# Start-up phase reworked: conditioning vector loaded on its own, remaining parameter vectors deferred into scheduled steps, early modulation blocks resized and reordered

A Trainium2 kernel in Tile, reviewed for correctness before it was run.

## The reference

~~~python
import jax, jax.numpy as jnp
from jax import lax
import numpy as np
D_MODEL = 1024
BATCH = 1
SEQ = 128
DEPTH = 1
DEC_BATCH = 1
DEC_SEQ = 1024
PAST_LEN = 128
GRID_W = 64
H_A = 4
DK_A = 128
DV_A = 128
D_A = H_A * DV_A
CONV_K = 5
CHUNK_A = 64
H_B = 4
DK_B = 64
DV_B = 128
D_B = H_B * DV_B
CHUNK_B = 128
ROPE_BASE = 10000.0
D_MIX = D_A + D_B
D_IN = 3 * D_A + D_A + 2 * H_A + 2 * H_A + 2 * H_B * DK_B + D_B + D_B
D_FF = 4 * D_MODEL
ALPHA = (2.0 * DEPTH) ** 0.25
BETA_DN = (8.0 * DEPTH) ** -0.25
kernel_name = "hybrid_deltanet_retention_dit_step"
def layer_norm(x, w=None, b=None, eps=1e-6):
    xf = x.astype(jnp.float32)
    mu = jnp.mean(xf, -1, keepdims=True)
    var = jnp.mean(jnp.square(xf - mu), -1, keepdims=True)
    y = (xf - mu) * lax.rsqrt(var + eps)
    if w is not None:
        y = y * w.astype(jnp.float32) + b.astype(jnp.float32)
    return y.astype(x.dtype)
def l2norm(x, eps=1e-6):
    return x * lax.rsqrt(jnp.sum(jnp.square(x), -1, keepdims=True) + eps)
def heads(t, n):
    return t.reshape(t.shape[0], t.shape[1], n, -1).transpose(0, 2, 1, 3)
def merge_heads(t):
    b, n, s, d = t.shape
    return t.transpose(0, 2, 1, 3).reshape(b, s, n * d)
def flip_t(t):
    return jnp.flip(t, axis=2)
def short_conv(x, w):
    T = x.shape[1]
    pad = (CONV_K - 1) // 2
    xp = jnp.pad(x, ((0, 0), (pad, CONV_K - 1 - pad), (0, 0)))
    y = sum(xp[:, k:k + T] * w[k] for k in range(CONV_K))
    return jax.nn.silu(y)
def axial_rope(x):
    T = x.shape[2]
    rows = T // GRID_W
    r = jnp.repeat(jnp.arange(rows, dtype=jnp.float32), GRID_W)
    col = jnp.tile(jnp.arange(GRID_W, dtype=jnp.float32), rows)
    nf = DK_B // 4
    inv = ROPE_BASE ** (-jnp.arange(nf, dtype=jnp.float32) / nf)
    ang = jnp.concatenate([r[:, None] * inv, col[:, None] * inv], -1)
    cos, sin = jnp.cos(ang), jnp.sin(ang)
    x1, x2 = jnp.split(x, 2, axis=-1)
    return jnp.concatenate([x1 * cos - x2 * sin, x1 * sin + x2 * cos], -1)
def gated_delta_chunked(q, k, v, g, beta, s0):
    Bt, H, T, DK = q.shape
    DV = v.shape[-1]
    C = CHUNK_A
    N = T // C
    qc = q.reshape(Bt, H, N, C, DK)
    kc = k.reshape(Bt, H, N, C, DK)
    vc = v.reshape(Bt, H, N, C, DV)
    gc = jnp.cumsum(g.reshape(Bt, H, N, C), -1)
    bc = beta.reshape(Bt, H, N, C)
    tri = jnp.tril(jnp.ones((C, C), bool))
    strict = jnp.tril(jnp.ones((C, C), bool), -1)
    diff = gc[..., :, None] - gc[..., None, :]
    L = jnp.where(tri, jnp.exp(jnp.where(tri, diff, 0.0)), 0.0)
    kb = kc * bc[..., None]
    M = jnp.where(strict, jnp.einsum('bhnid,bhnjd->bhnij', kb, kc) * L, 0.0)
    A = M + jnp.eye(C, dtype=M.dtype)
    rhs = jnp.concatenate([vc * bc[..., None], kb * jnp.exp(gc)[..., None]], -1)
    sol = lax.linalg.triangular_solve(A, rhs, left_side=True, lower=True, unit_diagonal=True)
    u, w = sol[..., :DV], sol[..., DV:]
    qk = jnp.where(tri, jnp.einsum('bhnid,bhnjd->bhnij', qc, kc) * L, 0.0)
    q_dec = qc * jnp.exp(gc)[..., None]
    k_dec = kc * jnp.exp(gc[..., -1:] - gc)[..., None]
    g_last = jnp.exp(gc[..., -1])
    def step(S, xs):
        u_i, w_i, qk_i, qd_i, kd_i, gl_i = xs
        v_new = u_i - jnp.einsum('bhcd,bhde->bhce', w_i, S)
        o = jnp.einsum('bhcd,bhde->bhce', qd_i, S) + jnp.einsum('bhij,bhje->bhie', qk_i, v_new)
        S = S * gl_i[..., None, None] + jnp.einsum('bhcd,bhce->bhde', kd_i, v_new)
        return S, o
    xs = (jnp.moveaxis(u, 2, 0), jnp.moveaxis(w, 2, 0), jnp.moveaxis(qk, 2, 0),
          jnp.moveaxis(q_dec, 2, 0), jnp.moveaxis(k_dec, 2, 0), jnp.moveaxis(g_last, 2, 0))
    s_final, o = lax.scan(step, s0, xs)
    o = jnp.moveaxis(o, 0, 2).reshape(Bt, H, T, DV)
    return o, s_final
def retention_log_decay():
    return jnp.log1p(-jnp.exp2(-5.0 - jnp.arange(H_B, dtype=jnp.float32)))
def retention_chunked(q, k, v, log_gamma, s0):
    Bt, H, T, DK = q.shape
    DV = v.shape[-1]
    C = CHUNK_B
    N = T // C
    pos = jnp.arange(C, dtype=jnp.float32)
    diff = pos[:, None] - pos[None, :]
    d_mask = jnp.where(diff >= 0, jnp.exp(log_gamma[:, None, None] * jnp.maximum(diff, 0.0)), 0.0)
    xi = jnp.exp(log_gamma[:, None] * (pos + 1.0))
    zeta = jnp.exp(log_gamma[:, None] * (C - 1.0 - pos))
    g_chunk = jnp.exp(log_gamma * C)
    qc = q.reshape(Bt, H, N, C, DK)
    kc = k.reshape(Bt, H, N, C, DK)
    vc = v.reshape(Bt, H, N, C, DV)
    scores = jnp.einsum('bhnid,bhnjd->bhnij', qc, kc) * d_mask[:, None]
    inner = jnp.einsum('bhnij,bhnje->bhnie', scores, vc)
    ds = jnp.einsum('bhncd,bhnce->bhnde', kc * zeta[:, None, :, None], vc)
    def step(s, ds_n):
        return s * g_chunk[:, None, None] + ds_n, s
    s_final, s_prev = lax.scan(step, s0, jnp.moveaxis(ds, 2, 0))
    s_prev = jnp.moveaxis(s_prev, 0, 2)
    cross = jnp.einsum('bhncd,bhnde->bhnce', qc * xi[:, None, :, None], s_prev)
    return (inner + cross).reshape(Bt, H, T, DV), s_final
def mixer(h, s_delta0, s_ret0, use_rope, w_in, conv_w, a_log, dt_bias, norm_a_w, gn_w, gn_b, w_o):
    Bt, T, _ = h.shape
    f32 = jnp.float32
    p = jnp.einsum('btd,de->bte', h, w_in).astype(f32)
    sizes = (3 * D_A, D_A, 2 * H_A, 2 * H_A, H_B * DK_B, H_B * DK_B, D_B, D_B)
    split_pts = np.cumsum(sizes)[:-1].tolist()
    qkv_a, gate_a, alpha_raw, beta_raw, q_b, k_b, v_b, gate_b = jnp.split(p, split_pts, axis=-1)
    qkv_a = short_conv(qkv_a, conv_w.astype(f32))
    qa, ka, va = jnp.split(qkv_a, 3, axis=-1)
    qa = l2norm(heads(qa, H_A)) * (DK_A ** -0.5)
    ka = l2norm(heads(ka, H_A))
    va = heads(va, H_A)
    g_log = -jnp.exp(a_log.astype(f32)) * jax.nn.softplus(alpha_raw.reshape(Bt, T, 2, H_A) + dt_bias.astype(f32))
    g_log = g_log.transpose(2, 0, 3, 1)
    beta = jax.nn.sigmoid(beta_raw.reshape(Bt, T, 2, H_A)).transpose(2, 0, 3, 1)
    sd0 = s_delta0.astype(f32)
    o_f, sd_f = gated_delta_chunked(qa, ka, va, g_log[0], beta[0], sd0[:, 0])
    o_bw, sd_b = gated_delta_chunked(flip_t(qa), flip_t(ka), flip_t(va), flip_t(g_log[1]), flip_t(beta[1]), sd0[:, 1])
    o_a = o_f + flip_t(o_bw)
    o_a = o_a * lax.rsqrt(jnp.mean(jnp.square(o_a), -1, keepdims=True) + 1e-6) * norm_a_w.astype(f32)
    o_a = merge_heads(o_a) * jax.nn.silu(gate_a)
    qb = heads(q_b, H_B) * (DK_B ** -0.5)
    kb = heads(k_b, H_B)
    vb = heads(v_b, H_B)
    if use_rope:
        qb = axial_rope(qb)
        kb = axial_rope(kb)
    lg = retention_log_decay()
    sr0 = s_ret0.astype(f32)
    r_f, sr_f = retention_chunked(qb, kb, vb, lg, sr0[:, 0])
    r_bw, sr_b = retention_chunked(flip_t(qb), flip_t(kb), flip_t(vb), lg[::-1], sr0[:, 1])
    o_r = r_f + flip_t(r_bw)
    o_r = merge_heads(layer_norm(o_r, eps=1e-5)) * gn_w.astype(f32) + gn_b.astype(f32)
    o_r = o_r * jax.nn.silu(gate_b)
    y = jnp.einsum('bte,ed->btd', jnp.concatenate([o_a, o_r], -1), w_o.astype(f32)).astype(h.dtype)
    return y, jnp.stack([sd_f, sd_b], 1), jnp.stack([sr_f, sr_b], 1)
def trunk(x, cond, s_delta, s_ret, use_rope, w_mod, b_mod, w_in, conv_w, a_log, dt_bias, norm_a_w,
          gn_w, gn_b, w_o, ln1_w, ln1_b, w_ff1, b_ff1, w_ff2, b_ff2, ln2_w, ln2_b):
    new_sd, new_sr = [], []
    for l in range(DEPTH):
        mod = jnp.einsum('bd,de->be', jax.nn.silu(cond), w_mod[l]) + b_mod[l]
        sh1, sc1, g1, sh2, sc2, g2 = jnp.split(mod[:, None, :], 6, axis=-1)
        h = layer_norm(x) * (1.0 + sc1) + sh1
        y, sd, sr = mixer(h, s_delta[:, l], s_ret[:, l], use_rope, w_in[l], conv_w[l], a_log[l], dt_bias[l],
                          norm_a_w[l], gn_w[l], gn_b[l], w_o[l])
        x = layer_norm(ALPHA * x + g1 * y, ln1_w[l], ln1_b[l])
        h = layer_norm(x) * (1.0 + sc2) + sh2
        f = jnp.einsum('btf,fd->btd', jnp.square(jax.nn.relu(jnp.einsum('btd,df->btf', h, w_ff1[l]) + b_ff1[l])),
                       w_ff2[l]) + b_ff2[l]
        x = layer_norm(ALPHA * x + g2 * f, ln2_w[l], ln2_b[l])
        new_sd.append(sd)
        new_sr.append(sr)
    return x, jnp.stack(new_sd, 1), jnp.stack(new_sr, 1)
def setup_inputs(seed: int = 0) -> dict:
    key = jax.random.key(seed)
    ks = jax.random.split(key, 24)
    nrm = jax.random.normal
    f32 = jnp.float32
    dt = jnp.exp(jax.random.uniform(ks[9], (DEPTH, 2, H_A), f32, np.log(1e-3), np.log(1e-1)))
    return {
        "x_prompt": nrm(ks[0], (BATCH, SEQ, D_MODEL), f32),
        "x_sample": nrm(ks[1], (DEC_BATCH, DEC_SEQ, D_MODEL), f32),
        "c": nrm(ks[2], (DEC_BATCH, D_MODEL), f32),
        "state_delta": 0.1 * nrm(ks[3], (DEC_BATCH, DEPTH, 2, H_A, DK_A, DV_A), f32),
        "state_ret": 0.5 * nrm(ks[4], (DEC_BATCH, DEPTH, 2, H_B, DK_B, DV_B), f32),
        "c_ctx": nrm(ks[5], (D_MODEL,), f32),
        "w_mod": 0.5 * D_MODEL ** -0.5 * nrm(ks[6], (DEPTH, D_MODEL, 6 * D_MODEL), f32),
        "b_mod": 0.02 * nrm(ks[7], (DEPTH, 6 * D_MODEL), f32),
        "w_in": D_MODEL ** -0.5 * nrm(ks[8], (DEPTH, D_MODEL, D_IN), f32),
        "conv_w": CONV_K ** -0.5 * nrm(ks[10], (DEPTH, CONV_K, 3 * D_A), f32),
        "a_log": jnp.log(jax.random.uniform(ks[11], (DEPTH, 2, H_A), f32, 1.0, 16.0)),
        "dt_bias": dt + jnp.log(-jnp.expm1(-dt)),
        "norm_a_w": 1.0 + 0.02 * nrm(ks[12], (DEPTH, DV_A), f32),
        "gn_w": 1.0 + 0.02 * nrm(ks[13], (DEPTH, D_B), f32),
        "gn_b": 0.02 * nrm(ks[14], (DEPTH, D_B), f32),
        "w_o": BETA_DN * D_MIX ** -0.5 * nrm(ks[15], (DEPTH, D_MIX, D_MODEL), f32),
        "ln1_w": 1.0 + 0.02 * nrm(ks[16], (DEPTH, D_MODEL), f32),
        "ln1_b": 0.02 * nrm(ks[17], (DEPTH, D_MODEL), f32),
        "w_ff1": D_MODEL ** -0.5 * nrm(ks[18], (DEPTH, D_MODEL, D_FF), f32),
        "b_ff1": 0.02 * nrm(ks[19], (DEPTH, D_FF), f32),
        "w_ff2": BETA_DN * D_FF ** -0.5 * nrm(ks[20], (DEPTH, D_FF, D_MODEL), f32),
        "b_ff2": 0.02 * nrm(ks[21], (DEPTH, D_MODEL), f32),
        "ln2_w": 1.0 + 0.02 * nrm(ks[22], (DEPTH, D_MODEL), f32),
        "ln2_b": 0.02 * nrm(ks[23], (DEPTH, D_MODEL), f32),
    }
def reference(x_prompt, x_sample, c, state_delta, state_ret, c_ctx, w_mod, b_mod, w_in, conv_w, a_log, dt_bias,
              norm_a_w, gn_w, gn_b, w_o, ln1_w, ln1_b, w_ff1, b_ff1, w_ff2, b_ff2, ln2_w, ln2_b):
    weights = (w_mod, b_mod, w_in, conv_w, a_log, dt_bias, norm_a_w, gn_w, gn_b, w_o,
               ln1_w, ln1_b, w_ff1, b_ff1, w_ff2, b_ff2, ln2_w, ln2_b)
    bp = x_prompt.shape[0]
    zero_sd = jnp.zeros((bp, DEPTH, 2, H_A, DK_A, DV_A), jnp.float32)
    zero_sr = jnp.zeros((bp, DEPTH, 2, H_B, DK_B, DV_B), jnp.float32)
    y_prompt, new_state_delta, new_state_ret = trunk(x_prompt, c_ctx[None, :], zero_sd, zero_sr, False, *weights)
    y_sample, _, _ = trunk(x_sample, c, state_delta, state_ret, True, *weights)
    return (y_prompt, y_sample, new_state_delta.astype(x_prompt.dtype), new_state_ret.astype(x_prompt.dtype))
_first_inputs = setup_inputs
def setup_inputs(seed=0):
    import zlib
    import numpy as np
    out = dict(_first_inputs(seed))
    spreads = {}
    factors = {'state_delta': 8.0,
     'state_ret': 8.0,
     'norm_a_w': 51.506,
     'gn_w': 50.507,
     'gn_b': 52.417,
     'ln1_w': 8.019,
     'ln1_b': 8.161,
     'b_ff1': 32.527,
     'b_ff2': 27.728,
     'ln2_w': 7.985,
     'ln2_b': 8.218}
    for name, (base, spread) in spreads.items():
        noise = np.random.default_rng([zlib.crc32(name.encode()), seed]).standard_normal(out[name].shape)
        drawn = base * np.exp(spread * noise) if base else spread * noise
        out[name] = __import__('jax').numpy.asarray(drawn.astype(out[name].dtype))
    for name, factor in factors.items():
        out[name] = (out[name] * factor).astype(out[name].dtype)
    return out
_narrow_inputs = setup_inputs
def setup_inputs(seed=0):
    out = dict(_narrow_inputs(seed))
    wider = {'norm_a_w': 4.65,
     'gn_w': 4.57,
     'gn_b': 4.61,
     'ln1_w': 3.13,
     'ln1_b': 3.18,
     'b_ff2': 3.17,
     'ln2_w': 3.17,
     'ln2_b': 3.18}
    for name, times in wider.items():
        mean = out[name].mean()
        out[name] = (mean + times * (out[name] - mean)).astype(out[name].dtype)
    return out
_drawn_inputs = setup_inputs
def setup_inputs(seed=0):
    import zlib
    import numpy as np
    out = dict(_drawn_inputs(seed))
    spreads = {}
    factors = {}
    for name, (base, spread) in spreads.items():
        noise = np.random.default_rng([zlib.crc32(name.encode()), seed]).standard_normal(out[name].shape)
        drawn = base * np.exp(spread * noise) if base else spread * noise
        out[name] = __import__('jax').numpy.asarray(drawn.astype(out[name].dtype))
    for name, factor in factors.items():
        out[name] = (out[name] * factor).astype(out[name].dtype)
    return out
~~~

## The kernel before

This version passed the check below.

Parts that the change does not touch are left out, as marked.

~~~python
from contextlib import ExitStack
import numpy as np
import concourse.bass as bass
import concourse.tile as tile
from concourse import mybir
from concourse._compat import with_exitstack
F32 = mybir.dt.float32
F32R = mybir.dt.float32r
AF = mybir.ActivationFunctionType
ALU = mybir.AluOpType
PSUM = bass.MemoryType.PSUM
DRAM = bass.MemoryType.DRAM
AX = mybir.AxisListType
D = 1024
NT = 1152
NCH = 9
DFF = 4096
ALPHA = 2.0 ** 0.25
FIN = "F0 S0 F1 F2 N0 H0^2500 F3 S2^150 S1^400 S3^150 N1 N2 F4^400 F5 H2^50 N3^150 F6 S4^6000 E3 F7 B6 F8 N4^1000 S5^6000 N5^6000 E1 E5^2500 B7 N6^150 N7^400 E6^150 E4^400 B8^50 E7^50 H8^150"
EB = 512
STA = "x0^150 x4^1000 m2 x1^1000 x5^150 x3^50 x2^400 x6^1000 m0^50 l1 x7^50 l0^50 l2^50 x8 l3^150 l4 m3 l5 m1^1000 g01 g00 l7^1000 l6^400 l8 g02 g03 g10 g21 g12^2500 g22^2500 g11^150 g20^1000 g14^400 g13^150 g23 g06^400 g27 g17 g05^2500 g24^6000 g26^50 g15^2500 g25^150 g04 g07^50 g16^150"
RET = "V2 K0 Q0^150 Z0 V0 S0 O0 V1^400 S1^2500 D^150 N0^150 T0 O1^1000 M1 Q1 N1^2500 T1 K1 Z1^50 M2^1000 M3^50 S2 M0^50 O2^2500 V3^150 N2 S3 T2 O3^1000 N3^1000 T3^50"
DEL = "P0 i0 v0^1000 P1^50 m0^2500 G1 i1 G5 v1^150 b0 s0 P2 G6 b1^50 n0 t0^6000 m1 i2^150 v2 s1 P3 i3 n1 b2^1000 t1^2500 m2 G7 v3 s2^50 G0^150 G4 b3^2500 G2 m3 W^1000 n2 t2^150 s3^400 G3^50 n3^400 O^150 R0 t3^50 R1^1000 R2 R3 R4 R5"
OPS = "L0 M0 L1^1000 L2^400 L3^1000 M1 A0^400 A1 M2 B0^150 A2 L4^400 B1 M3 C0 M4 A3 L5 L6^50 B2 C1 M5 L7 L8 A4 M6 B3 C3 M7 C2 A5 B4 A6^400 B5 A7 M8 C4 C5 B6"
FFS = "F11 F01 A8 B7 B8^2500 F12 F02 C7 F21 C6^150 C8^6000 F22"
NEG = -1.0e30
C_ID, C_TF, C_TB, C_ONE, C_MASK, C_DR, C_XI, C_ZETA, C_GAM, C_SEL, C_AB, C_END = (
    0, 128, 256, 384, 512, 768, 1280, 1792, 1800, 1804, 1806, 1822,
)
def shape_constants():
    i = np.arange(128)
    pack = np.zeros((128, C_END), np.float64)
    pack[:, C_ID:C_ID + 128] = np.eye(128)
    pack[:, C_TF:C_TF + 128] = i[:, None] <= i[None, :]
    pack[:, C_TB:C_TB + 128] = i[:, None] >= i[None, :]
    pack[:, C_ONE:C_ONE + 128] = 1.0
    pack[:, C_MASK:C_MASK + 128] = np.where(i[:, None] <= i[None, :], 0.0, NEG)
    pack[:, C_MASK + 128:C_MASK + 256] = np.where(i[:, None] >= i[None, :], 0.0, NEG)
    lg = np.log1p(-np.exp2(np.float32(-5.0) - np.arange(4, dtype=np.float32))).astype(np.float32).astype(np.float64)
    for h in range(4):
        lf, lb = lg[h], lg[3 - h]
        d = i[None, :] - i[:, None]
        m = np.where(d >= 0, np.exp(lf * np.maximum(d, 0)), 0.0)
        m = m + np.where(d <= 0, np.exp(lb * np.maximum(-d, 0)), 0.0)
        pack[:, C_DR + h * 128:C_DR + (h + 1) * 128] = 0.125 * m
        pack[:64, C_XI + h * 128:C_XI + (h + 1) * 128] = 0.125 * np.exp(lf * (i[None, :] + 1.0))
        pack[64:, C_XI + h * 128:C_XI + (h + 1) * 128] = 0.125 * np.exp(lb * (128.0 - i[None, :]))
        pack[:, C_ZETA + 2 * h] = np.exp(lf * (127.0 - i))
        pack[:, C_ZETA + 2 * h + 1] = np.exp(lb * i)
        pack[:64, C_GAM + h] = np.exp(lf * 128.0)
        pack[64:, C_GAM + h] = np.exp(lb * 128.0)
    for g in range(4):
        for c in range(2):
            pack[32 * g + c, C_SEL + c] = 1.0
        for c in range(16):
            pack[32 * g + c, C_AB + c] = 1.0
    t = np.arange(1024)
    inv = (10000.0 ** (-np.arange(16, dtype=np.float32) / np.float32(16))).astype(np.float32)
    ang = np.concatenate(
        [(t // 64).astype(np.float32)[:, None] * inv, (t % 64).astype(np.float32)[:, None] * inv], -1
    ).astype(np.float32).astype(np.float64)
    cos, sin = np.cos(ang).T, np.sin(ang).T
    rope = np.zeros((128, 2, 1024))
    for b in range(4):
        rope[32 * b:32 * b + 32, 0] = cos
        rope[32 * b:32 * b + 32, 1] = sin if b % 2 else -sin
    return pack.astype(np.float32), rope.reshape(128, 2048).astype(np.float32)
@with_exitstack
def layer_kernel(ctx: ExitStack, tc: tile.TileContext, A, O):
    nc = tc.nc
    V, S, G, T = nc.vector, nc.scalar, nc.gpsimd, nc.tensor
    def dma(out, in_):
        nc.sync.dma_start(out=out, in_=in_)
    xp, xs = A["x_prompt"][0], A["x_sample"][0]
    yp, ys = O[0][0], O[1][0]
    w_mod, w_in, w_o = A["w_mod"][0], A["w_in"][0], A["w_o"][0]
    w_ff1, w_ff2 = A["w_ff1"][0], A["w_ff2"][0]
    sdelta, sret = A["state_delta"][0, 0], A["state_ret"][0, 0]
    nsd, nsr = O[2][0, 0], O[3][0, 0]
    cpack, crope = A["c_pack"], A["c_rope"]
    def xrow(t):
        return xp if t == 0 else xs[(t - 1) * 128:t * 128]
    def yrow(t):
        return yp if t == 0 else ys[(t - 1) * 128:t * 128]
    cpool = ctx.enter_context(tc.tile_pool(name="cpool", bufs=1))
    dram = ctx.enter_context(tc.tile_pool(name="dram", bufs=1, space=DRAM))
    hpool = ctx.enter_context(tc.tile_pool(name="hpool", bufs=1))
    wpool = ctx.enter_context(tc.tile_pool(name="wpool", bufs=1))
    psum = ctx.enter_context(tc.tile_pool(name="psum", bufs=1, space=PSUM))
    banks = dict(mm=2, s=3, c0=1, c1=1, co=1)
    turns = dict(mm=["mm"], s=["s"])
    def pt(tag):
        return psum.tile([128, 512], F32, tag=tag, name=tag, bufs=banks[tag])
    def pmm():
        turns["mm"].append(turns["mm"].pop(0))
        return pt(turns["mm"][-1])
    def pss():
        turns["s"].append(turns["s"].pop(0))
        return pt(turns["s"][-1])
    GD = dram.tile([4, 1024], F32, name="GD")
    GR = dram.tile([72, 128], F32, name="GR")
    OT = dram.tile([1024, NT], F32, name="OT")
    GT = dram.tile([1024, NT], F32, name="GT")
    X1 = dram.tile([NT, 1024], F32, name="X1")
    ident = cpool.tile([128, 128], F32, name="ident")
    dma(ident, cpack[:, C_ID:C_ID + 128])
    sel = cpool.tile([128, 2], F32, name="sel")
    dma(sel, cpack[:, C_SEL:C_SEL + 2])
    vec1 = cpool.tile([128, 73], F32, name="vec1")
    vec2 = cpool.tile([128, 92], F32, name="vec2")
    modT = cpool.tile([128, 48, 2], F32, name="modT")
    ex = cpool.tile([128, 2, 9], F32, name="ex")
    one = cpool.tile([128, 1], F32, name="one")
    G.memset(one, 1.0)
    G.memset(ex[:, 0, :], -0.5)
    G.memset(ex[:, 1, :], 0.5)
    beta, ngc, egc, ekd, egl = (
        cpool.tile([128, 9, 8], F32, name=n) for n in ("beta", "ngc", "egc", "ekd", "egl")
    )
    def pool(name, side="left"):
        p = tc.tile_pool(name=name, bufs=1, side=side, reuse_waits="tile")
        e = ExitStack()
        p = e.enter_context(p)
        return p, e.close
    def sb(pool, shape, tag, bufs=1, dt=F32):
        return pool.tile(shape, dt, tag=tag, name=tag, bufs=bufs)
    def rsqrt(pool, out, in_, n):
        G.tensor_tensor(out=out, in0=in_, in1=ex[:, 0, 0:n], op=ALU.pow)
    def split(pool_hi, pool_lo, src):
        S.copy(out=pool_hi, in_=src)
        V.tensor_tensor(out=pool_lo, in0=src, in1=pool_hi.bitcast(F32), op=ALU.subtract)
    def load_split(hi, lo, raw, src):
        dma(raw, src)
        split(hi, lo, raw)
    def w_tiles():
        return (
            sb(wpool, [128, 4, 128], "wh", 4, F32R), sb(wpool, [128, 4, 128], "wl", 4, F32R),
            sb(wpool, [128, 4, 128], "wr", 2),
        )
    def load_w(src):
        w = []
        for k in (0, 4):
            hi, lo, raw = w_tiles()
            load_split(hi, lo, raw, src[128 * k:128 * k + 512].rearrange("(k p) c -> p k c", p=128))
            w.append((hi, lo))
        return w
    hH, hL = [None] * 3, [None] * 3
    def new_h():
        for c in range(3):
            hH[c] = sb(hpool, [128, 8, 384], f"hH{c}", 1, F32R)
            hL[c] = sb(hpool, [128, 8, 384], f"hL{c}", 1, F32R)
    def dense(w, c):
# ... lines 153 to 160 left out
        return p
    def mod_raw_mm(pool, tag, bufs, e0, n, pp, w):
        p = pp()
        for c0 in range(0, n, w):
            for i in range(2):
                raw = sb(pool, [128, 4, w], tag, bufs)
                src = w_mod[512 * i:512 * i + 512, e0 + c0:e0 + c0 + w]
                dma(raw, src.rearrange("(k p) c -> p k c", p=128))
                for q in range(4):
                    T.matmul(
                        p[32 * q:32 * q + 32, c0:c0 + w], cs[:, 4 * i + q, :], raw[:, q, :], start=(i == 0), stop=(i == 1),
                        tile_position=(0, 32 * q),
                    )
        return p
    def mod_block(pool, tag, bufs, e0, n, spool, stag, sbufs, pp=pss, pq=pss, w=512):
        p = mod_raw_mm(pool, tag, bufs, e0, n, pp, w)
        part = sb(spool, [128, n], stag, sbufs)
        S.copy(out=part, in_=p[:, 0:n])
        q = pq()
        if e0 // 1024 in (2, 5):
            T.matmul(q[0:2, 0:n], sel, part, start=True, stop=True)
            brow = sb(spool, [128, n], stag, sbufs)[0:2]
            dma(brow, A["b_mod"][0:1, e0:e0 + n].to_broadcast([2, n]))
            V.tensor_tensor(out=brow, in0=q[0:2, 0:n], in1=brow, op=ALU.add)
            v = 0 if e0 // 1024 == 2 else 2
            dma(GD[v:v + 2, e0 % 1024:e0 % 1024 + n], brow)
        else:
            m = n // 128
            for j in range(m):
                T.matmul(q[:, 2 * j:2 * j + 2], part[:, 128 * j:128 * j + 128], sel, start=True, stop=True)
            e = e0 // 128
            V.tensor_tensor(
                out=modT[:, e:e + m, :], in0=q[:, 0:2 * m].rearrange("p (a b) -> p a b", b=2),
                in1=vec1[:, 16 + e:16 + e + m, None].to_broadcast([128, m, 2]), op=ALU.add,
            )
            if e0 // 1024 in (1, 4):
                V.tensor_scalar(out=modT[:, e:e + m, :], in0=modT[:, e:e + m, :], scalar1=1.0, scalar2=None, op0=ALU.add)
    def stats(pool, x, n, eps):
        h = n // 512
        st = sb(pool, [128, 2, 6], "lnst", 2)
        for j in range(h):
            V.bn_stats(out=st[:, j, :], in_=x[:, 512 * j:512 * j + 512])
        mv = sb(pool, [128, 4], "lnmv", 4)
        V.bn_aggr(out=mv[:, 0:2], in_=st[:, 0:h, :])
        V.tensor_scalar(out=mv[:, 2:3], in0=mv[:, 0:1], scalar1=-1.0, scalar2=None, op0=ALU.mult)
        V.tensor_scalar(out=mv[:, 1:2], in0=mv[:, 1:2], scalar1=eps, scalar2=None, op0=ALU.add)
        rsqrt(pool, mv[:, 3:4], mv[:, 1:2], 1)
        return mv
    def act_normalise(pool, out, x, mv):
        G.tensor_tensor(out=mv[:, 2:3], in0=mv[:, 2:3], in1=mv[:, 3:4], op=ALU.mult)
        S.activation(out=out, in_=x, func=AF.Identity, scale=mv[:, 3:4], bias=mv[:, 2:3])
    fin = {}
    def act_stats(pool, x, n, eps):
        if "trash" not in fin:
            fin["trash"] = flat(sb(hpool, [128, 8, 384], "hH0", 1))[:, 0:n]
        mv = sb(pool, [128, 4], "lnmv", 4)
        S.activation(out=x, in_=x, func=AF.Identity, accum_out=mv[:, 0:1])
        S.mul(out=mv[:, 2:3], in_=mv[:, 0:1], mul=-1.0 / n)
        S.activation(out=fin["trash"], in_=x, func=AF.Square, bias=mv[:, 2:3], accum_out=mv[:, 1:2])
        V.tensor_scalar(out=mv[:, 1:2], in0=mv[:, 1:2], scalar1=1.0 / n, scalar2=eps, op0=ALU.mult, op1=ALU.add)
        rsqrt(pool, mv[:, 3:4], mv[:, 1:2], 1)
        return mv
    def run(order, stages):
        for step in order.split():
            name, _, ahead = step.partition("^")
            if ahead:
                tc.cur_priority -= int(ahead)
            stages[name[0]](int(name[1:] or 0))
            if ahead:
                tc.cur_priority += int(ahead)
    new_h()
    de, close_de = pool("da", "right")
    cs = sb(de, [128, 8, 32], "cs")
    G.memset(cs, 0.0)
    with tc.tile_pool(name="start", bufs=1) as st:
        xts = {}
        def x_load(t):
            xts[t] = sb(st, [128, 1024], "x", 9)
            dma(xts[t], xrow(t))
        r1 = sb(st, [73, 128], "r1")
        dma(r1[0:8], A["c_ctx"].rearrange("(a b) -> a b", b=128))
        dma(r1[8:16], A["c"][0].rearrange("(a b) -> a b", b=128))
        dma(r1[16:64], A["b_mod"][0].rearrange("(a b) -> a b", b=128))
        dma(r1[64:68], A["gn_w"][0].rearrange("(a b) -> a b", b=128))
        dma(r1[68:72], A["gn_b"][0].rearrange("(a b) -> a b", b=128))
        dma(r1[72:73], A["norm_a_w"])
        r2 = sb(st, [92, 128], "r2")
        dma(r2[0:60], A["conv_w"][0].rearrange("t (a b) -> (t a) b", b=128))
        dma(r2[60:92], A["b_ff1"][0].rearrange("(a b) -> a b", b=128))
        p = pss()
        T.transpose(p[:, 0:73], r1, ident[0:73, 0:73])
        V.tensor_copy(out=vec1, in_=p[:, 0:73])
        p = pss()
        T.transpose(p[:, 0:92], r2, ident[0:92, 0:92])
        V.tensor_copy(out=vec2, in_=p[:, 0:92])
        S.activation(out=cs[:, :, 0], in_=vec1[:, 0:8], func=AF.Silu)
        S.activation(out=cs[:, :, 1], in_=vec1[:, 8:16], func=AF.Silu)
        turns["s"] = ["s", "s", "s", "mm", "mm"]
        def mod_early(e):
            mod_block(
                st, "wm", 4, EB * e, EB, st, "part", 2, lambda: pt(("co", "c1")[EB * e // 1024]), lambda: pt("c0")
            )
        def ln_x(t):
            act_normalise(st, xts[t], xts[t], stats(st, xts[t], 1024, 1e-6))
        def modulate_x(i):
            c, k = divmod(i, 10)
            p = pss()
            for j in range(3):
                T.transpose(p[:, 128 * j:128 * j + 128], xts[3 * c + j][:, 128 * k:128 * k + 128], ident)
            tmp = sb(st, [128, 384], "tmp", 3)
            for lo_, hi_, m in [(0, 128, 0), (128, 384, 1)] if c == 0 else [(0, 384, 1)]:
                S.activation(
                    out=hH[c][:, k, lo_:hi_], in_=p[:, lo_:hi_], func=AF.Identity,
                    scale=modT[:, 8 + k, m:m + 1], bias=modT[:, k, m:m + 1],
                )
                if c < 2:
                    V.tensor_scalar(
                        out=tmp[:, lo_:hi_], in0=p[:, lo_:hi_], scalar1=modT[:, 8 + k, m:m + 1],
                        scalar2=modT[:, k, m:m + 1], op0=ALU.mult, op1=ALU.add,
                    )
                else:
                    S.activation(
                        out=tmp[:, lo_:hi_], in_=p[:, lo_:hi_], func=AF.Identity,
                        scale=modT[:, 8 + k, m:m + 1], bias=modT[:, k, m:m + 1],
                    )
            (G if k % 2 else V).tensor_tensor(
                out=hL[c][:, k, :], in0=tmp, in1=hH[c][:, k, :].bitcast(F32), op=ALU.subtract
            )
        run(STA, dict(m=mod_early, l=ln_x, g=modulate_x, x=x_load))
    turns["s"] = ["s"]
    def flat(t, n=NT):
        return t.rearrange("p a b -> p (a b)")
    def decay():
        with tc.tile_pool(name="ab", bufs=1, side="right", reuse_waits="tile") as rp:
            selab = sb(rp, [128, 16], "selab")
            dma(selab, cpack[:, C_AB:C_AB + 16])
            wr = sb(rp, [128, 8, 32], "abr")
            G.memset(wr, 0.0)
            dma(wr[:, :, 0:16], w_in[:, 2048:2064].rearrange("(k p) c -> p k c", p=128))
            ab = sb(rp, [128, 9, 16], "ab")
            q = pt("c1")
            for c in range(3):
                p = pmm()
                for i in range(2):
                    for a, y in enumerate((hH, hL)):
                        for g_ in range(4):
                            T.matmul(
                                p[32 * g_:32 * g_ + 32, 0:384], wr[:, 4 * i + g_, :], y[c][:, 4 * i + g_, :].bitcast(F32),
                                start=(i == a == 0), stop=(i == a == 1), tile_position=(0, 32 * g_),
                            )
                part = sb(rp, [128, 384], "part", 2)
                S.copy(out=part, in_=p[:, 0:384])
                for j in range(3):
                    n = 3 * c + j
                    T.matmul(q[:, 16 * n:16 * n + 16], part[:, 128 * j:128 * j + 128], selab, start=True, stop=True)
            V.tensor_copy(out=ab, in_=q[:, 0:144].rearrange("p (a b) -> p a b", b=16))
            dtb = sb(rp, [128, 8], "dtb")
            dma(dtb, A["dt_bias"].rearrange("z d h -> z (d h)").to_broadcast([128, 8]))
            na = sb(rp, [128, 8], "na")
            dma(na, A["a_log"].rearrange("z d h -> z (d h)").to_broadcast([128, 8]))
            S.activation(out=na, in_=na, func=AF.Exp)
            t1 = sb(rp, [128, 9, 8], "t1")
            t2 = sb(rp, [128, 9, 8], "t2")
            g = sb(rp, [128, 9, 8], "g")
            gcs = sb(rp, [128, 9, 8], "gcs")
            V.tensor_tensor(out=t1, in0=ab[:, :, 0:8], in1=dtb[:, None, :].to_broadcast([128, 9, 8]), op=ALU.add)
            S.activation(out=t2, in_=t1, func=AF.Abs)
            S.activation(out=t2, in_=t2, func=AF.Exp, scale=-1.0)
            S.activation(out=beta, in_=ab[:, :, 8:16], func=AF.Exp, scale=-1.0)
            S.activation(out=t2, in_=t2, func=AF.Ln, bias=1.0)
            V.scalar_tensor_tensor(out=g, in0=t1, scalar=0.0, in1=t2, op0=ALU.max, op1=ALU.add)
            V.scalar_tensor_tensor(
# ... lines 333 to 336 left out
            tri = sb(rp, [128, 3, 128], "tri")
            dma(tri.rearrange("p a b -> p (a b)"), cpack[:, C_TF:C_TF + 384])
            p = pss()
            for d in range(2):
                T.matmul(p[:, 36 * d:36 * d + 36], tri[:, d, :], g[:, :, 4 * d:4 * d + 4], start=True, stop=True)
            T.matmul(p[:, 72:144], tri[:, 2, :], flat(g), start=True, stop=True)
            for d in range(2):
                V.tensor_copy(
                    out=gcs[:, :, 4 * d:4 * d + 4], in_=p[:, 36 * d:36 * d + 36].rearrange("p (a b) -> p a b", b=4)
                )
            S.activation(out=egc, in_=gcs, func=AF.Exp)
            V.tensor_scalar(out=ngc, in0=gcs, scalar1=-1.0, scalar2=None, op0=ALU.mult)
            S.activation(out=egl, in_=p[:, 72:144].rearrange("p (a b) -> p a b", b=8), func=AF.Exp)
            V.tensor_tensor(out=ekd, in0=p[:, 72:144].rearrange("p (a b) -> p a b", b=8), in1=gcs, op=ALU.subtract)
            S.activation(out=ekd, in_=ekd, func=AF.Exp)
            p = pss()
            T.transpose(p[0:72, 0:128], flat(gcs), ident)
            gct = sb(rp, [72, 128], "gct")
            S.copy(out=gct, in_=p[0:72, 0:128])
            dma(GR, gct)
    with tc.tile_pool(name="ret", bufs=1) as rp:
        cosin = sb(rp, [128, 2, 1024], "cosin")
        dma(cosin.rearrange("p a b -> p (a b)"), crope)
        dret = sb(rp, [128, 4, 128], "dret")
        dma(dret.rearrange("p a b -> p (a b)"), cpack[:, C_DR:C_DR + 512])
        xi = sb(rp, [128, 4, 128], "xi")
        dma(xi.rearrange("p a b -> p (a b)"), cpack[:, C_XI:C_XI + 512])
        zg = sb(rp, [128, 12], "zg")
        dma(zg, cpack[:, C_ZETA:C_ZETA + 12])
        def proj(col, dst):
            w = load_w(w_in[:, col:col + 128])
# ... lines 368 to 388 left out
        def r_decayed(pr):
            kT = rs["k", pr]
            kz = sb(rp, [128, 9, 4, 64], "kz")
            for n0 in (0, 4, 8):
                m = min(4, 9 - n0)
                p = pss()
                for j in range(m):
                    T.transpose(p[:, 128 * j:128 * j + 128], kT[:, n0 + j, :], ident)
                for j in range(m):
                    V.tensor_tensor(
# ... lines 399 to 406 left out
        def r_mod(h):
            for eb in (4 + 2 * h, 5 + 2 * h):
                mod_block(rp, "wm", 2, 512 * eb, 512, rp, "part", 2, lambda: pt("co"), lambda: pt("c0"), 256)
        def r_values(h):
            vT = sb(rp, [128, 9, 128], "vT", 1)
            proj(2576 + 128 * h, vT)
            vt = sb(rp, [128, 9, 128], "vt", 2)
            for n0 in (0, 4, 8):
                m = min(4, 9 - n0)
                p = pss()
                for j in range(m):
                    T.transpose(p[:, 128 * j:128 * j + 128], vT[:, n0 + j, :], ident)
                S.copy(out=flat(vt)[:, 128 * n0:128 * (n0 + m)], in_=p[:, 0:128 * m])
            rs["v", h] = vt
        def r_states(h):
# ... lines 422 to 431 left out
            for n0 in (0, 1, 5):
                m = 1 if n0 == 0 else 4
                p = pss()
                for j in range(m):
                    T.matmul(
# ... lines 437 to 463 left out
        def r_out(h):
# ... lines 465 to 469 left out
            for n0 in (0, 4, 8):
                m = min(4, 9 - n0)
                p = pss()
                for j in range(m):
                    T.matmul(
# ... lines 475 to 481 left out
                )
                p = pss()
                for j in range(m):
                    n = n0 + j
# ... lines 486 to 511 left out
        def r_store(h):
            o = rs["o", h]
            for n0 in (0, 4, 8):
                m = min(4, 9 - n0)
                p = pss()
                for j in range(m):
                    T.transpose(p[:, 128 * j:128 * j + 128], o[:, n0 + j, :], ident)
                oe = sb(rp, [128, 512], "oe", 2)
                S.activation(
                    out=oe[:, 0:128 * m], in_=p[:, 0:128 * m], func=AF.Identity,
                    scale=vec1[:, 64 + h:65 + h], bias=vec1[:, 68 + h:69 + h],
                )
                dma(OT[512 + 128 * h:640 + 128 * h, 128 * n0:128 * (n0 + m)], oe[:, 0:128 * m])
        run(RET, dict(
            K=r_keys, Q=r_queries, Z=r_decayed, M=r_mod, V=r_values, S=r_states, O=r_out, N=r_norm, T=r_store,
            D=lambda i: decay(),
# ... lines 528 to 531 left out
    maskfb = sb(db, [128, 2, 128], "maskfb")
    dma(maskfb.rearrange("p a b -> p (a b)"), cpack[:, C_MASK:C_MASK + 256])
    st = {}
    def off(n):
        return 128 * n + (4 if n else 0)
    def project(h):
        qk = sb(dp if h % 2 else de, [128, 2, 1156], f"qk{h % 2}", 1)
        vy = sb(de, [128, 1156], "vy", 1)
        for i, ct in enumerate((4 + h, h, 8 + h)):
# ... lines 541 to 551 left out
            y = qk[:, i, :] if i < 2 else vy
            S.activation(out=y, in_=raw[:, 2:1158], func=AF.Copy, scale=vec2[:, 24 + ct:25 + ct])
            for tap in (0, 1, 3, 4):
                V.scalar_tensor_tensor(
                    out=y, in0=raw[:, tap:tap + 1156], scalar=vec2[:, 12 * tap + ct:12 * tap + ct + 1],
                    in1=y, op0=ALU.mult, op1=ALU.add,
                )
            S.activation(out=y, in_=y, func=AF.Silu)
            if i < 2:
                if i == 0:
                    ss = sb(dp, [128, 2, 9], "ss", 2)
                for n0 in (0, 4, 8):
                    m = min(4, 9 - n0)
                    p = pss()
                    for j in range(m):
                        o_ = off(n0 + j)
                        T.transpose(p[:, 128 * j:128 * j + 128], y[:, o_:o_ + 128], ident)
                    for j in range(m):
                        pj = p[:, 128 * j:128 * j + 128]
                        S.activation(out=pj, in_=pj, func=AF.Square, accum_out=ss[:, i, n0 + j:n0 + j + 1])
            if i == 0:
                sc = sb(dp, [128, 3, 9], "sc", 2)
# ... lines 574 to 584 left out
                )
        st[h] = dict(qk=qk, vy=vy, ss=ss, sc=sc, cc=cc)
    def intra(h):
        q_ = st[h]
        qk, cc = q_["qk"], q_["cc"]
        UP = sb(dp if h % 2 else db, [128, 18, 2, 128], f"UP{h % 2}", 1)
        for g3 in range(3):
# ... lines 592 to 600 left out
            for j in range(3):
                n = 3 * g3 + j
                for d in range(2):
                    S.activation(
                        out=gr[:, j, d, :], in_=gr[:, j, d, :], func=AF.Exp,
                        bias=ngc[:, n, 4 * d + h:4 * d + h + 1],
                    )
                p = pss()
                T.matmul(
                    p[:, 0:256], qk[:, 0, off(n):off(n) + 128], qk[:, :, off(n):off(n) + 128], start=True, stop=True
# ... lines 611 to 618 left out
    def invert(h):
        UP = st[h]["UP"]
        D1 = dram.tile([2, 4, 9, 32, 32], F32, tag="D1", name="D1", bufs=2)
        D2 = dram.tile([2, 36, 1024], F32, tag="D2", name="D2", bufs=2)
        N = sb(db, [128, 32, 32], "invA", 1)[0:100]
        R = sb(db, [128, 32, 32], "invB", 1)[0:100]
# ... lines 625 to 654 left out
    def merge(h):
        UP = st[h]["UP"]
        XT = flat(sb(db, [128, 32, 32], "invA", 1))[:, 0:864].rearrange("p (n i) -> p n i", i=96)
        G.memset(XT[0:32, :, 32:64], 0.0)
        G.memset(XT[96:128, :, 0:32], 0.0)
        VV = flat(sb(db, [128, 32, 32], "invB", 1))
# ... lines 661 to 666 left out
        for b in range(4):
            for d in range(2):
                if b != (3 if d == 0 else 0):
                    x0 = 32 * (b % 2) if b // 2 == d else 64
                    V.transpose(
                        out=XT[32 * b:32 * b + 32, :, x0:x0 + 32],
                        in_=UP[32 * b:32 * b + 32, 9 * d:9 * d + 9, 0, 32 * b:32 * b + 32],
                    )
        pa, pb = [None, None], [None, None]
        for d in range(2):
            one, two = (0, 32) if d == 0 else (32, 0)
            xc = 32 * d
            pa[d] = pt(f"c{d}")
            for n in range(9):
                for base in (0, 64):
                    a, b = base + one, base + two
                    x0 = xc if base == 64 * d else 64
                    T.matmul(
                        pa[d][b:b + 32, 32 * n:32 * n + 32], blk(d, a, n, b),
                        XT[a:a + 32, n, x0:x0 + 32], start=True, stop=True, tile_position=(a, b),
                    )
            for i, base in enumerate((0, 64)):
# ... lines 689 to 694 left out
        for d in range(2):
            one, two = (0, 32) if d == 0 else (32, 0)
            keep = 64 * d
            xc = 32 * d
            pb[d] = pt(f"c{d}")
            for n in range(9):
                for base in (0, 64):
# ... lines 702 to 719 left out
        for n0, m in ((0, 5), (5, 4)):
            for d in range(2):
                a, b = 64 * d, 64 - 64 * d
                pa[d] = pt(f"c{d}")
                for j in range(m):
                    T.matmul(
# ... lines 726 to 732 left out
            for d in range(2):
                a, b = 64 * d, 64 - 64 * d
                pb[d] = pt(f"c{d}")
                for j in range(m):
                    T.matmul(
# ... lines 738 to 743 left out
    def by_token(h):
        q_ = st[h]
        qk, vy, sc = q_["qk"], q_.pop("vy"), q_["sc"]
        vn = sb(dp, [128, 9, 128], "vn", 1)
        kt = sb(dp, [128, 9, 128], "kt", 1)
        for n0 in (0, 4, 8):
            m = min(4, 9 - n0)
            p = pss()
            for j in range(m):
                o_ = off(n0 + j)
                T.transpose(p[:, 128 * j:128 * j + 128], vy[:, o_:o_ + 128], ident)
            V.scalar_tensor_tensor(
                out=vn[:, n0:n0 + m], in0=p[:, 0:128 * m].rearrange("p (a b) -> p a b", b=128), scalar=-1.0,
                in1=sc[:, 2, n0:n0 + m, None].to_broadcast([128, m, 128]), op0=ALU.mult, op1=ALU.mult,
            )
            p = pss()
            for j in range(m):
                o_ = off(n0 + j)
                T.transpose(p[:, 128 * j:128 * j + 128], qk[:, 0, o_:o_ + 128], ident)
            S.copy(out=flat(kt)[:, 128 * n0:128 * (n0 + m)], in_=p[:, 0:128 * m])
        q_.update(vn=vn, kt=kt)
    def scan(h):
        q_ = st[h]
        qk, UP, vn, kt, cc = q_["qk"], q_["UP"], q_["vn"], q_["kt"], q_["cc"]
        o = sb(dp, [128, 9, 128], "o", 1)
# ... lines 769 to 774 left out
        for step in (8, 0, 1, 2, 3, 4, 5, 6, 7) if h == 3 else range(9):
            for d in range(2):
# ... lines 777 to 782 left out
                else:
                    p = pt(f"c{d}")
                    T.matmul(p[:, 0:128], qk[:, 0, off(n):off(n) + 128], old, start=True, stop=True)
                    r = sb(dp, [128, 128], f"r{d}", 1)
# ... lines 787 to 789 left out
                    )
                p = pt(f"c{d}")
                T.matmul(p[:, 0:128], UP[:, m_, 0, :], r, start=True, stop=True)
                last = (d == 0 and n == 8) or (d == 1 and n == 1)
                if not last:
                    y2 = sb(dp, [128, 128], f"yd{d}", 1)
                    S.activation(out=y2, in_=p[:, 0:128], func=AF.Copy, scale=cc[:, 1, n, d:d + 1])
                y = sb(dp, [128, 128], f"yv{d}", 2)
                S.copy(out=y, in_=p[:, 0:128])
                if not last:
                    p = pt(f"c{d}")
                    T.matmul(p[:, 0:128], kt[:, n, :], y2, start=True, stop=True)
                    if n == 0:
# ... lines 803 to 805 left out
                    else:
# ... lines 807 to 811 left out
                        Sd[d] = s_
                p = pt("co")
                if n > 0:
                    T.matmul(p[:, 128:256], qk[:, 1, off(n):off(n) + 128], old, start=True, stop=True)
# ... lines 816 to 822 left out
                elif first:
                    S.activation(out=o[:, n, :], in_=p[:, 128:256], func=AF.Copy, scale=egc[:, n, e:e + 1])
                    V.tensor_tensor(out=o[:, n, :], in0=o[:, n, :], in1=p[:, 0:128], op=ALU.subtract)
                else:
# ... lines 827 to 831 left out
                if not first:
                    S.activation(out=y, in_=o[:, n, :], func=AF.Square, accum_out=ms[:, 0, n:n + 1])
        q_.update(o=o, ms=ms)
    def norm(h):
        o, ms, ss = st[h]["o"], st[h]["ms"], st[h]["ss"]
        V.tensor_scalar(out=ms[:, 1], in0=ss[:, 1], scalar1=1e-6, scalar2=1.28e-4, op0=ALU.add, op1=ALU.mult)
        for a, b in ((2, 8), (0, 2), (8, 9)) if h == 3 else ((0, 9),):
# ... lines 839 to 845 left out
    def to_channels(h):
        o = st[h]["o"]
        for n0 in (4, 0, 8):
            m = min(4, 9 - n0)
            if h == 3:
                g_ = sb(dp, [128, 512], "oe", 2)[:, 0:128 * m]
                dma(g_, GT[384:512, 128 * n0:128 * (n0 + m)])
            p = pss()
            for j in range(m):
                T.transpose(p[:, 128 * j:128 * j + 128], o[:, n0 + j, :], ident)
            if h == 3:
                V.scalar_tensor_tensor(
                    out=g_, in0=p[:, 0:128 * m], scalar=vec1[:, 72:73], in1=g_, op0=ALU.mult, op1=ALU.mult
                )
                split(o3[:, 0, 128 * n0:128 * (n0 + m)], o3[:, 1, 128 * n0:128 * (n0 + m)], g_)
            else:
                oe = sb(dp, [128, 512], "oe", 2)
                S.activation(out=oe[:, 0:128 * m], in_=p[:, 0:128 * m], func=AF.Identity, scale=vec1[:, 72:73])
                dma(OT[128 * h:128 * h + 128, 128 * n0:128 * (n0 + m)], oe[:, 0:128 * m])
        del st[h]
    def gate(h):
        col = 1536 + 128 * h if h < 4 else 3088 + 128 * (h - 4)
        w = load_w(w_in[:, col:col + 128])
        for c in range(3):
            p = dense(w, c)
            gt = sb(dp, [128, 384], "gt", 2)
            S.activation(out=gt, in_=p[:, 0:384], func=AF.Silu)
            dma(GT[128 * h:128 * h + 128, 384 * c:384 * c + 384], gt)
    def load_wo(k):
# ... lines 875 to 878 left out
    ORDER = (4, 5, 3, 6, 7, 8, 2, 1, 0)
# ... lines 880 to 895 left out
    def half_out(i):
# ... lines 897 to 907 left out
        for j in range(2):
            p = (pss, pmm)[j]()
            js = slice(512 * j, 512 * j + 512)
            out_mm(p, x, 4, js, True, True)
# ... lines 912 to 924 left out
    run(DEL, dict(
        P=project, i=intra, v=invert, b=by_token, m=merge, s=scan, n=norm, t=to_channels, G=gate, R=half_out,
        W=close_early, O=open_o3,
    ))
    close_dp()
    turns.update(mm=["mm", "mm", "c0"], s=["s", "s", "s", "c1", "co"])
    new_h()
    op, close_op = pool("op")
# ... lines 933 to 1001 left out
    NF = 32
# ... lines 1003 to 1036 left out
    with tc.tile_pool(name="fp", bufs=1) as fp:
# ... lines 1038 to 1113 left out
        for b, fs in enumerate(blocks):
# ... lines 1115 to 1119 left out
            if final:
# ... lines 1121 to 1123 left out
                run(FIN, dict(
                    F=lambda t: last_ff2(b, fs, t),
                    S=lambda t: mvs.update({t: act_stats(fp, acc[t], 1024, 1e-6)}),
                    B=lambda t: mvs.update({t: stats(fp, acc[t], 1024, 1e-6)}),
                    N=lambda t: act_normalise(fp, acc[t], acc[t], mvs[t]),
                    E=lambda t: finish(t, (V, G)),
                    H=lambda t: finish(t, (G, G)),
                    X=lambda t: finish(t, (V, V)),
# ... lines 1132 to 1139 left out
_INS = [
# ... lines 1141 to 1143 left out
_OUTS = [(1, 128, 1024), (1, 1024, 1024), (1, 1, 2, 4, 128, 128), (1, 1, 2, 4, 64, 128)]
def kernel(**inputs):
# ... lines 1146 to 1151 left out
    for name, a in host.items():
        arrays[f"in_{name}_dram"] = a
        args[name] = nc.dram_tensor(f"in_{name}_dram", a.shape, mybir.dt.from_np(a.dtype), kind="ExternalInput").ap()
    outs = [
        nc.dram_tensor(f"out_{i}_dram", shape, F32, kind="ExternalOutput").ap() for i, shape in enumerate(_OUTS)
# ... lines 1157 to 1162 left out
~~~

## The change

The change shortens the path to the first modulation matmul. The conditioning rows `c_ctx` and `c` go into a small tile `rc`, are transposed first, and feed Silu straight from PSUM. The other parameter vectors become schedulable steps `v0` and `v1`. The 2048 early modulation columns are cut into two blocks of 512 and four of 256 through `EARLY`, so that channel groups 0–3 can be modulated before the later weights arrive. `STA` is rewritten as a plain order without priority boosts.

~~~diff
--- before.py
+++ after.py
@@ -16,10 +16,13 @@
 NCH = 9
 DFF = 4096
 ALPHA = 2.0 ** 0.25
 FIN = "F0 S0 F1 F2 N0 H0^2500 F3 S2^150 S1^400 S3^150 N1 N2 F4^400 F5 H2^50 N3^150 F6 S4^6000 E3 F7 B6 F8 N4^1000 S5^6000 N5^6000 E1 E5^2500 B7 N6^150 N7^400 E6^150 E4^400 B8^50 E7^50 H8^150"
-EB = 512
-STA = "x0^150 x4^1000 m2 x1^1000 x5^150 x3^50 x2^400 x6^1000 m0^50 l1 x7^50 l0^50 l2^50 x8 l3^150 l4 m3 l5 m1^1000 g01 g00 l7^1000 l6^400 l8 g02 g03 g10 g21 g12^2500 g22^2500 g11^150 g20^1000 g14^400 g13^150 g23 g06^400 g27 g17 g05^2500 g24^6000 g26^50 g15^2500 g25^150 g04 g07^50 g16^150"
+EARLY = ((1024, 512), (0, 512), (1536, 256), (512, 256), (1792, 256), (768, 256))
+STA = (
+    "x0 x1 x2 v0 m0 l0 l1 l2 x3 x4 m1 l3 l4 x5 x6 g00 g01 g02 g03 l5 l6 m2 x7 x8 g10 g11 g12 g13 l7 l8 m3 "
+    "g20 g21 g22 g23 v1 g04 g05 g14 g15 g24 g25 m4 m5 g06 g07 g16 g17 g26 g27"
+)
 RET = "V2 K0 Q0^150 Z0 V0 S0 O0 V1^400 S1^2500 D^150 N0^150 T0 O1^1000 M1 Q1 N1^2500 T1 K1 Z1^50 M2^1000 M3^50 S2 M0^50 O2^2500 V3^150 N2 S3 T2 O3^1000 N3^1000 T3^50"
 DEL = "P0 i0 v0^1000 P1^50 m0^2500 G1 i1 G5 v1^150 b0 s0 P2 G6 b1^50 n0 t0^6000 m1 i2^150 v2 s1 P3 i3 n1 b2^1000 t1^2500 m2 G7 v3 s2^50 G0^150 G4 b3^2500 G2 m3 W^1000 n2 t2^150 s3^400 G3^50 n3^400 O^150 R0 t3^50 R1^1000 R2 R3 R4 R5"
 OPS = "L0 M0 L1^1000 L2^400 L3^1000 M1 A0^400 A1 M2 B0^150 A2 L4^400 B1 M3 C0 M4 A3 L5 L6^50 B2 C1 M5 L7 L8 A4 M6 B3 C3 M7 C2 A5 B4 A6^400 B5 A7 M8 C4 C5 B6"
 FFS = "F11 F01 A8 B7 B8^2500 F12 F02 C7 F21 C6^150 C8^6000 F22"
@@ -102,11 +105,9 @@
     OT = dram.tile([1024, NT], F32, name="OT")
     GT = dram.tile([1024, NT], F32, name="GT")
     X1 = dram.tile([NT, 1024], F32, name="X1")
     ident = cpool.tile([128, 128], F32, name="ident")
-    dma(ident, cpack[:, C_ID:C_ID + 128])
     sel = cpool.tile([128, 2], F32, name="sel")
-    dma(sel, cpack[:, C_SEL:C_SEL + 2])
     vec1 = cpool.tile([128, 73], F32, name="vec1")
     vec2 = cpool.tile([128, 92], F32, name="vec2")
     modT = cpool.tile([128, 48, 2], F32, name="modT")
     ex = cpool.tile([128, 2, 9], F32, name="ex")
@@ -236,30 +237,39 @@
         xts = {}
         def x_load(t):
             xts[t] = sb(st, [128, 1024], "x", 9)
             dma(xts[t], xrow(t))
-        r1 = sb(st, [73, 128], "r1")
-        dma(r1[0:8], A["c_ctx"].rearrange("(a b) -> a b", b=128))
-        dma(r1[8:16], A["c"][0].rearrange("(a b) -> a b", b=128))
-        dma(r1[16:64], A["b_mod"][0].rearrange("(a b) -> a b", b=128))
-        dma(r1[64:68], A["gn_w"][0].rearrange("(a b) -> a b", b=128))
-        dma(r1[68:72], A["gn_b"][0].rearrange("(a b) -> a b", b=128))
-        dma(r1[72:73], A["norm_a_w"])
-        r2 = sb(st, [92, 128], "r2")
-        dma(r2[0:60], A["conv_w"][0].rearrange("t (a b) -> (t a) b", b=128))
-        dma(r2[60:92], A["b_ff1"][0].rearrange("(a b) -> a b", b=128))
+        rc = sb(st, [16, 128], "rc")
+        dma(rc[0:8], A["c_ctx"].rearrange("(a b) -> a b", b=128))
+        dma(rc[8:16], A["c"][0].rearrange("(a b) -> a b", b=128))
+        dma(ident, cpack[:, C_ID:C_ID + 128])
+        dma(sel, cpack[:, C_SEL:C_SEL + 2])
         p = pss()
-        T.transpose(p[:, 0:73], r1, ident[0:73, 0:73])
-        V.tensor_copy(out=vec1, in_=p[:, 0:73])
-        p = pss()
-        T.transpose(p[:, 0:92], r2, ident[0:92, 0:92])
-        V.tensor_copy(out=vec2, in_=p[:, 0:92])
-        S.activation(out=cs[:, :, 0], in_=vec1[:, 0:8], func=AF.Silu)
-        S.activation(out=cs[:, :, 1], in_=vec1[:, 8:16], func=AF.Silu)
+        T.transpose(p[:, 0:16], rc, ident[0:16, 0:16])
+        S.activation(out=cs[:, :, 0], in_=p[:, 0:8], func=AF.Silu)
+        S.activation(out=cs[:, :, 1], in_=p[:, 8:16], func=AF.Silu)
+        def vectors(i):
+            if i == 0:
+                r1 = sb(st, [73, 128], "r1")
+                dma(r1[0:48], A["b_mod"][0].rearrange("(a b) -> a b", b=128))
+                dma(r1[48:52], A["gn_w"][0].rearrange("(a b) -> a b", b=128))
+                dma(r1[52:56], A["gn_b"][0].rearrange("(a b) -> a b", b=128))
+                dma(r1[56:57], A["norm_a_w"])
+                p = pss()
+                T.transpose(p[:, 0:57], r1[0:57], ident[0:57, 0:57])
+                V.tensor_copy(out=vec1[:, 16:73], in_=p[:, 0:57])
+            else:
+                r2 = sb(st, [92, 128], "r2")
+                dma(r2[0:60], A["conv_w"][0].rearrange("t (a b) -> (t a) b", b=128))
+                dma(r2[60:92], A["b_ff1"][0].rearrange("(a b) -> a b", b=128))
+                p = pss()
+                T.transpose(p[:, 0:92], r2, ident[0:92, 0:92])
+                V.tensor_copy(out=vec2, in_=p[:, 0:92])
         turns["s"] = ["s", "s", "s", "mm", "mm"]
-        def mod_early(e):
+        def mod_early(i):
+            e0, n = EARLY[i]
             mod_block(
-                st, "wm", 4, EB * e, EB, st, "part", 2, lambda: pt(("co", "c1")[EB * e // 1024]), lambda: pt("c0")
+                st, "wm", 4, e0, n, st, "part", 2, lambda: pt(("co", "c1")[e0 // 1024]), lambda: pt("c0"), n
             )
         def ln_x(t):
             act_normalise(st, xts[t], xts[t], stats(st, xts[t], 1024, 1e-6))
         def modulate_x(i):
@@ -285,9 +295,9 @@
                     )
             (G if k % 2 else V).tensor_tensor(
                 out=hL[c][:, k, :], in0=tmp, in1=hH[c][:, k, :].bitcast(F32), op=ALU.subtract
             )
-        run(STA, dict(m=mod_early, l=ln_x, g=modulate_x, x=x_load))
+        run(STA, dict(v=vectors, m=mod_early, l=ln_x, g=modulate_x, x=x_load))
     turns["s"] = ["s"]
     def flat(t, n=NT):
         return t.rearrange("p a b -> p (a b)")
     def decay():
~~~

## The check

The check is the build for the chip, then a run in the instruction-level simulator with its race detector on. The run must end, and the outputs must be finite and agree with the reference within bounds. The ways it can end:

A. it passes
B. a data race: two accesses to the same memory (SBUF, PSUM or DRAM) that nothing orders, a PSUM bank conflict among them
C. a semaphore race: a wait that different increments can meet, or an increment or clear that is not ordered with a wait and can change what the wait sees
D. deadlock or hang: instructions wait on each other for ever, whether the build finds the cycle, the simulator stops, or the run times out
E. NaN or inf turns up in an output or on the way
F. wrong values: finite, but they differ from the reference by more than the check allows
G. a read of memory that was never written or still holds another tile's data, or an access out of bounds
H. the build refuses the kernel: no space, an operand or instruction that the hardware rules do not allow, or a check of the builder such as low-precision accumulation
I. the chip stops the program with an error

## The review, before the run

**Order of the new `STA`.** Tile derives dependencies from trace order, so each producer must be traced before its reader.
- `modulate_x` with channel block k reads `modT[:, k]` and `modT[:, 8 + k]`.
- `m0` (1024, 512) writes columns 8–11, and `m1` (0, 512) writes 0–3. Both precede `g00`.
- `m2` (1536, 256) writes 12–13 and `m3` (512, 256) writes 4–5. Both precede `g04`.
- `m4` writes 14–15 and `m5` writes 6–7. Both precede `g06`.
- The six blocks tile 0..2047 with no gap. `r_mod` starts at `512 * 4`, so the modulation columns are complete.
- The 24 `g` steps cover c = 0..2 and k = 0..7 once each.
- `l0 l1 l2` precede `g00`, `l5` precedes `g10`, and `l7 l8` precede `g20`. Every `x` precedes its `l`.

**The +1 on the scale.** `e0 // 1024 in (1, 4)` holds for 1024, 1536 and 1792 and fails for 0, 512 and 768, as wanted.

**`vec1`.** `r1` rows 0:48, 48:52, 52:56 and 56:57 land at columns 16:64, 64:68, 68:72 and 72 through `V.tensor_copy(out=vec1[:, 16:73], ...)`. These match the visible readers: `16 + e`, `64 + h`, `68 + h` and `72:73`. Columns 0:16 are now never written, and their only visible readers were the two removed Silu inputs. Only 57 of the 73 rows of `r1` are written, and the transpose reads `r1[0:57]`. `v0` precedes `m0`, so the bias is ready.

**`vec2`.** `v1` runs inside the start pool, well before the convolution reads it.

**`cs`.** `rc[0:8]` and `rc[8:16]` hold the same rows as before. After the transpose, `p[:, 0:8]` is the old `vec1[:, 0:8]`, so both Silu calls see the same values from PSUM. ScalarE may read PSUM. The `G.memset(cs, 0.0)` comes first and the other 30 columns stay zero.

**`ident` and `sel`.** Their DMAs moved, but both are traced before the first transpose and the first `sel` matmul.

**PSUM.** A block of n = 256 with `w = n` makes one pass of c0.
- Four groups write `p[32 * q:32 * q + 32, 0:256]`, each in its own quadrant, with start on i = 0 and accumulation on i = 1. The Trainium skill page "PSUM — Partial Sum Buffer" puts the clearing of written bits at bank × quadrant, so the four groups do not disturb each other.
- `("co", "c1")[e0 // 1024]` indexes only 0 or 1.
- `part` copies exactly the written columns, and `q` writes 2m columns and reads 2m.

**Slots.** Six blocks make 12 `wm` tiles in 4 slots and 6 `part` tiles in 2. Each tile's last reader is traced before its slot is wanted again. The nine `x` tiles have nine slots. Transposes for `g` can hold all five `s`/`mm` banks while waiting for `modT`. The modulation path needs only c0, c1 and co, plus the banks of the `rc` transpose and of `v0`, both claimed earlier, so no cycle closes. `v1` waits only for its DMAs and a bank.

**Space.** Start now holds x 36 KiB, wm 32, part 4, tmp 4.5, and rc, r1 and r2 at 1.5, about 78 KiB. With hpool 72, wpool 20, constants about 3 and the visible `da` tiles about 15, these add up to about 188 KiB, against about 208 usable. The net growth is 512 bytes.

**Names.** `EB` is gone and its only visible uses are replaced. `run` receives `v=vectors`. The closures see `st` as the pool because `run` is called inside the `with`.

**Numerics.** Each output keeps the same contraction order. Narrower blocks change no sum.

**Least trusted place.** Tags `wm` and `part` now carry two shapes, 512 and 256 wide, where each visible tag elsewhere keeps one allocation shape. Slots are sized to the largest tile of a tag, and the larger is traced first, so this should hold. Hidden uses of `EB` or `vec1[:, 0:16]` are the other residue.

Chances: A 93%, B 1%, C 0.5%, D 1.5%, E 0.5%, F 1%, G 1%, H 1.3%, I 0.2%.

Forecast: A

## The result

The version passed the check.

## An earlier try

An earlier version of this change read memory that it had not written, or went out of bounds:

~~~text
RuntimeError: Attempt to read data for sbuf tensor vec1_76 (id: 8) accessed memory that's uninitialized
~~~

From that version to this one:

~~~diff
--- before.py
+++ after.py
@@ -13,19 +13,19 @@
 AX = mybir.AxisListType
 D = 1024
 NT = 1152
 NCH = 9
 DFF = 4096
 ALPHA = 2.0 ** 0.25
 FIN = "F0 S0 F1 F2 N0 H0^2500 F3 S2^150 S1^400 S3^150 N1 N2 F4^400 F5 H2^50 N3^150 F6 S4^6000 E3 F7 B6 F8 N4^1000 S5^6000 N5^6000 E1 E5^2500 B7 N6^150 N7^400 E6^150 E4^400 B8^50 E7^50 H8^150"
 EARLY = ((1024, 512), (0, 512), (1536, 256), (512, 256), (1792, 256), (768, 256))
 STA = (
-    "x0 x1 x2 m0 l0 l1 l2 v0 x3 x4 m1 l3 l4 x5 x6 g00 g01 g02 g03 l5 l6 m2 x7 x8 g10 g11 g12 g13 l7 l8 m3 "
+    "x0 x1 x2 v0 m0 l0 l1 l2 x3 x4 m1 l3 l4 x5 x6 g00 g01 g02 g03 l5 l6 m2 x7 x8 g10 g11 g12 g13 l7 l8 m3 "
     "g20 g21 g22 g23 v1 g04 g05 g14 g15 g24 g25 m4 m5 g06 g07 g16 g17 g26 g27"
 )
 RET = "V2 K0 Q0^150 Z0 V0 S0 O0 V1^400 S1^2500 D^150 N0^150 T0 O1^1000 M1 Q1 N1^2500 T1 K1 Z1^50 M2^1000 M3^50 S2 M0^50 O2^2500 V3^150 N2 S3 T2 O3^1000 N3^1000 T3^50"
 DEL = "P0 i0 v0^1000 P1^50 m0^2500 G1 i1 G5 v1^150 b0 s0 P2 G6 b1^50 n0 t0^6000 m1 i2^150 v2 s1 P3 i3 n1 b2^1000 t1^2500 m2 G7 v3 s2^50 G0^150 G4 b3^2500 G2 m3 W^1000 n2 t2^150 s3^400 G3^50 n3^400 O^150 R0 t3^50 R1^1000 R2 R3 R4 R5"
 OPS = "L0 M0 L1^1000 L2^400 L3^1000 M1 A0^400 A1 M2 B0^150 A2 L4^400 B1 M3 C0 M4 A3 L5 L6^50 B2 C1 M5 L7 L8 A4 M6 B3 C3 M7 C2 A5 B4 A6^400 B5 A7 M8 C4 C5 B6"
 FFS = "F11 F01 A8 B7 B8^2500 F12 F02 C7 F21 C6^150 C8^6000 F22"
 NEG = -1.0e30
 C_ID, C_TF, C_TB, C_ONE, C_MASK, C_DR, C_XI, C_ZETA, C_GAM, C_SEL, C_AB, C_END = (
     0, 128, 256, 384, 512, 768, 1280, 1792, 1800, 1804, 1806, 1822,
~~~

## Which parts matter

Each of these was run through the same check:

- the change without its part at lines 106 to 108 (from `dma(ident, cpack[:, C_ID:C_ID + 128])`) of the kernel before: passed the check

## Why

The riskiest place is the bias column of `vec1`, and the earlier try decides it. Every early block adds its bias through `in1=vec1[:, 16 + e:16 + e + m, None].to_broadcast([128, m, 2])`. For `m0`, `EARLY[0]` is (1024, 512), so e = 8 and m = 4, and the read covers columns 24 to 27.

The only writer of those columns is now `V.tensor_copy(out=vec1[:, 16:73], in_=p[:, 0:57])`, inside `vectors(0)`. Dependencies follow the order in which the code issues instructions. In this version `STA` begins `x0 x1 x2 v0 m0`, so the copy comes first and the add waits for it.

The earlier try had `m0 l0 l1 l2 v0`. There the read came before any write, so no producer existed to wait for. The run stopped with "Attempt to read data for sbuf tensor vec1_76 (id: 8) accessed memory that's uninitialized". Moving `v0` ahead of `m0` is the only difference between the two versions. `m1` already stood after `v0` in that try, so `m0` was the only block ahead of its bias.

Columns 0 to 15 of `vec1` are never written now. They held the conditioning rows, whose two Silu readers now take `p[:, 0:8]` and `p[:, 8:16]` straight from PSUM. The pass is in line with no remaining line reading those columns, since the simulator would have refused a read like that of the bias add in the earlier try. Nor are rows 57 to 72 of `r1` read, because the transpose takes `r1[0:57]`.

The row offsets keep their meaning. `r1` rows 0:48, 48:52, 52:56 and 56:57 land in columns 16:64, 64:68, 68:72 and 72, where the visible readers look. Copying to columns 0:57 instead would have given `m0` the wrong bias rows and left columns 57 to 72 unwritten, where the readers at 64 and above look (not run).

The same rule of order governs `modT`. `m2` and `m3` write blocks 12–13 and 4–5 before `g04`. `m4` and `m5` write 14–15 and 6–7 before `g06`. Placing a `g` step ahead of its block would repeat the earlier fault on `modT` (not run).

The PSUM banks are reused safely. Blocks alternate c1 and co through `("co", "c1")[e0 // 1024]`, each with one slot. `m2` needs c1 again, and the last reader of the tile `m0` put there, `S.copy(out=part, in_=p[:, 0:n])`, comes earlier in code order. The c0 tile is freed by the bias add of the block before. These waits point backwards in code order, and the build and the run ended without a deadlock.

Within one bank the four groups write separate 32-partition strips. The Trainium skill page "PSUM — Partial Sum Buffer" gives the clearing of written bits per bank and quadrant, so `start=(i == 0)` in one strip leaves the others alone.

The run that kept the early `ident` and `sel` loads also passed, with both constants loaded twice. Removing those lines is therefore not needed for a correct result.

The evidence does not settle whether the block sizes or the rest of the new order matter, since no run isolates them. No run shows whether the start-up became faster.

## On a chip

The pass covers ordering, initialised reads and agreement within the bounds in the simulator. A chip run would still have to confirm the values after Silu. No chip timing is shown.

## The review in hindsight

The forecast was right. The step that decided it was "`v0` precedes `m0`, so the bias is ready", together with the check that the copy lands at `16 + e`; the earlier try failed at exactly that ordering. The accounting of columns 0:16 of `vec1` also held.

One weakness is the ranking. The review named the mixed widths of `wm` and `part` as the least trusted place. A tag's slots are sized to its largest tile whatever the order, so "the larger is traced first" was not what made that safe. The narrow margin lay at `v0` and `m0`, adjacent steps in a string, where swapping the two is enough to leave columns 24 to 27 unwritten at their first read. The review gave that one short sentence.

## What to carry to other kernels

When a load that used to run up front becomes a schedulable step, list every reader of the tile it fills and check that the step comes before the first of them in code order. Automatic dependencies follow that order, and a read issued before its only write has nothing to wait for. Where a tile is left partly unwritten, match the written columns against each remaining reader by number. Here a single token in an order string separated a passing run from an uninitialised read.
